# Depthwise-convolution taps of the later prompt tiles moved from the Vector engine to the Scalar engine, with a new schedule and a new second staging buffer

A Trainium2 kernel in raw Bass, reviewed for correctness before it was run.

## The reference

~~~python
import math
import jax, jax.numpy as jnp
from jax import lax
import numpy as np
D_MODEL = 1024
BATCH = 1
SEQ = 512
DEPTH = 1
DEC_BATCH = 8
DEC_SEQ = 4
PAST_LEN = 1024
PAGE_SIZE = 128
D_CONV = D_MODEL // 2
CONV_W = 31
N_HEADS = 16
HEAD_DIM = D_MODEL // N_HEADS
N_KV_HEADS = 4
KV_GROUP = N_HEADS // N_KV_HEADS
IDX_HEADS = 8
IDX_DIM = 64
TOPK_MAX = 256
Q_BLOCK = 128
ROPE_THETA = 500000.0
ROPE_FRAC = 4
PEER_HEADS = 8
PEER_NKEYS = 128
PEER_N_EXPERTS = PEER_NKEYS * PEER_NKEYS
PEER_DQ = 128
PEER_TOPK = 16
PEER_BLOCK = 128
ALPHA = (2.0 * DEPTH) ** 0.25
BETA = (8.0 * DEPTH) ** -0.25
LN_EPS = 1e-5
kernel_name = 'gated_conformer_dsa_peer_decoder_step'
def _proj_layout():
    sizes = (2 * D_CONV, N_HEADS * HEAD_DIM, N_KV_HEADS * HEAD_DIM, N_KV_HEADS * HEAD_DIM,
             IDX_HEADS * IDX_DIM, IDX_DIM, IDX_HEADS, D_MODEL, D_MODEL)
    pts, acc = [], 0
    for s in sizes[:-1]:
        acc += s
        pts.append(acc)
    return sizes, pts
def layer_norm(x, g, b):
    xf = x.astype(jnp.float32)
    mu = jnp.mean(xf, axis=-1, keepdims=True)
    var = jnp.mean(jnp.square(xf - mu), axis=-1, keepdims=True)
    return ((xf - mu) * lax.rsqrt(var + LN_EPS) * g + b).astype(x.dtype)
def partial_rope(x, pos):
    d = x.shape[-1]
    r = d // ROPE_FRAC
    half = r // 2
    inv = jnp.power(ROPE_THETA, -jnp.arange(half, dtype=jnp.float32) / half)
    ang = pos.astype(jnp.float32)[:, None] * inv
    cos = jnp.cos(ang)[:, None, :]
    sin = jnp.sin(ang)[:, None, :]
    x1 = x[..., :half].astype(jnp.float32)
    x2 = x[..., half:r].astype(jnp.float32)
    rot = jnp.concatenate([x1 * cos - x2 * sin, x2 * cos + x1 * sin], axis=-1)
    return jnp.concatenate([rot.astype(x.dtype), x[..., r:]], axis=-1)
def glu(z):
    a, b = jnp.split(z, 2, axis=-1)
    return a * jax.nn.sigmoid(b)
def project_inputs(x, pos, w_in):
    N, T, _ = x.shape
    _, pts = _proj_layout()
    z = jnp.einsum('ntd,dc->ntc', x, w_in)
    glu_in, q, k, v, qi, ki, wi, g_conv, g_attn = jnp.split(z, pts, axis=-1)
    u = glu(glu_in)
    q = partial_rope(q.reshape(N, T, N_HEADS, HEAD_DIM), pos)
    k = partial_rope(k.reshape(N, T, N_KV_HEADS, HEAD_DIM), pos)
    v = v.reshape(N, T, N_KV_HEADS, HEAD_DIM)
    qi = partial_rope(qi.reshape(N, T, IDX_HEADS, IDX_DIM), pos)
    ki = partial_rope(ki[:, :, None, :], pos)[:, :, 0, :]
    return u, q, k, v, qi, ki, wi, g_conv, g_attn
def conformer_conv(u, prev, conv_w, conv_b, conv_ln_g, conv_ln_b, w_conv_out):
    full = jnp.concatenate([prev, u], axis=1)
    y = lax.conv_general_dilated(full, conv_w[:, None, :], window_strides=(1,), padding='VALID',
                                 dimension_numbers=('NWC', 'WIO', 'NWC'),
                                 feature_group_count=D_CONV) + conv_b
    y = jax.nn.silu(layer_norm(y, conv_ln_g, conv_ln_b))
    out = jnp.einsum('ntc,cd->ntd', y, w_conv_out)
    return out, full[:, -(CONV_W - 1):]
def indexer_scores(qi, wi, ki):
    s = jax.nn.relu(jnp.einsum('nqhd,nld->nqhl', qi, ki).astype(jnp.float32))
    w = wi.astype(jnp.float32) * (IDX_HEADS * IDX_DIM) ** -0.5
    return jnp.einsum('nqh,nqhl->nql', w, s)
def select_keys(score, qpos, topk):
    kpos = jnp.arange(score.shape[-1], dtype=jnp.int32)
    adm = kpos[None, None, :] <= qpos[None, :, None]
    top_s, idx = lax.top_k(jnp.where(adm, score, -jnp.inf), topk)
    return idx, jnp.isfinite(top_s)
def sparse_attend(q, ks, vs, valid):
    N, tq = q.shape[:2]
    qg = q.reshape(N, tq, N_KV_HEADS, KV_GROUP, HEAD_DIM)
    s = jnp.einsum('nqhgd,nqkhd->nqhgk', qg, ks).astype(jnp.float32) * HEAD_DIM ** -0.5
    s = jnp.where(valid[:, :, None, None, :], s, -jnp.inf)
    p = jax.nn.softmax(s, axis=-1)
    o = jnp.einsum('nqhgk,nqkhd->nqhgd', p.astype(vs.dtype), vs)
    return o.reshape(N, tq, N_HEADS * HEAD_DIM)
_gather_rows = jax.vmap(lambda a, i: jnp.take(a, i, axis=0))
def attn_prompt(q, k, v, qi, ki, wi):
    N, T = q.shape[:2]
    topk = min(TOPK_MAX, T // 4)
    nb = T // Q_BLOCK
    pos = jnp.arange(T, dtype=jnp.int32)
    def blocks(a):
        return a.reshape((N, nb, Q_BLOCK) + a.shape[2:]).swapaxes(0, 1)
    def body(xs):
        qb, qib, wib, pb = xs
        idx, valid = select_keys(indexer_scores(qib, wib, ki), pb, topk)
        return sparse_attend(qb, _gather_rows(k, idx), _gather_rows(v, idx), valid)
    o = lax.map(body, (blocks(q), blocks(qi), blocks(wi), pos.reshape(nb, Q_BLOCK)))
    return o.swapaxes(0, 1).reshape(N, T, N_HEADS * HEAD_DIM)
def attn_sample(q, k_new, v_new, qi, ki_new, wi, cache_k, cache_v, cache_kidx, page_table):
    N, tq = q.shape[:2]
    past = page_table.shape[1] * PAGE_SIZE
    L = past + tq
    topk = min(TOPK_MAX, L // 4)
    ki_past = cache_kidx[page_table].reshape(N, past, IDX_DIM)
    ki_all = jnp.concatenate([ki_past, ki_new.astype(ki_past.dtype)], axis=1)
    qpos = past + jnp.arange(tq, dtype=jnp.int32)
    idx, valid = select_keys(indexer_scores(qi, wi, ki_all), qpos, topk)
    in_past = (idx < past)[..., None, None]
    pidx = jnp.minimum(idx, past - 1)
    n_idx = jnp.arange(N, dtype=jnp.int32)[:, None, None]
    phys = page_table[n_idx, pidx // PAGE_SIZE]
    slot = pidx % PAGE_SIZE
    nidx = jnp.clip(idx - past, 0, tq - 1)
    ks = jnp.where(in_past, cache_k[phys, slot], _gather_rows(k_new, nidx))
    vs = jnp.where(in_past, cache_v[phys, slot], _gather_rows(v_new, nidx))
    return sparse_attend(q, ks, vs, valid)
def peer_ffn(x2, peer_w_query, peer_keys1, peer_keys2, peer_u, peer_v):
    n = x2.shape[0]
    qh = jnp.einsum('nd,dhk->nhk', x2, peer_w_query)
    q1, q2 = qh[..., :PEER_DQ // 2], qh[..., PEER_DQ // 2:]
    s1 = jnp.einsum('nhk,hmk->nhm', q1, peer_keys1).astype(jnp.float32)
    s2 = jnp.einsum('nhk,hmk->nhm', q2, peer_keys2).astype(jnp.float32)
    t1, i1 = lax.top_k(s1, PEER_TOPK)
    t2, i2 = lax.top_k(s2, PEER_TOPK)
    cand = (t1[..., :, None] + t2[..., None, :]).reshape(n, PEER_HEADS, PEER_TOPK * PEER_TOPK)
    cidx = (i1[..., :, None] * PEER_NKEYS + i2[..., None, :]).reshape(n, PEER_HEADS, PEER_TOPK * PEER_TOPK)
    ts, j = lax.top_k(cand, PEER_TOPK)
    eidx = jnp.take_along_axis(cidx, j, axis=-1)
    g = jax.nn.softmax(ts, axis=-1)
    u = peer_u[eidx]
    v = peer_v[eidx]
    a = jax.nn.gelu(jnp.einsum('nd,nhed->nhe', x2, u).astype(jnp.float32), approximate=False)
    return jnp.einsum('nhe,nhed->nd', (g * a).astype(v.dtype), v)
def merge_and_channel_mix(x, conv_out, attn_out, g_conv, g_attn, w_out, ln1_g, ln1_b,
                          peer_w_query, peer_keys1, peer_keys2, peer_u, peer_v, ln2_g, ln2_b, blocked):
    m = jax.nn.sigmoid(g_conv) * conv_out + jax.nn.sigmoid(g_attn) * attn_out
    h = layer_norm(ALPHA * x + jnp.einsum('ntd,de->nte', m, w_out), ln1_g, ln1_b)
    N, T, D = h.shape
    h2 = h.reshape(N * T, D)
    fn = lambda hb: peer_ffn(hb, peer_w_query, peer_keys1, peer_keys2, peer_u, peer_v)
    if blocked:
        f = lax.map(fn, h2.reshape(-1, PEER_BLOCK, D)).reshape(N * T, D)
    else:
        f = fn(h2)
    return layer_norm(ALPHA * h + f.reshape(N, T, D), ln2_g, ln2_b)
def setup_inputs(seed: int = 0) -> dict:
    key = jax.random.key(seed)
    ks = jax.random.split(key, 24)
    n_pages = PAST_LEN // PAGE_SIZE
    n_used = DEC_BATCH * n_pages
    n_pool = n_used + max(1, n_used // 4)
    nrm = lambda k, shape: jax.random.normal(k, shape, dtype=jnp.float32)
    sizes, _ = _proj_layout()
    col_scale = jnp.concatenate([jnp.full((s,), sc, dtype=jnp.float32) for s, sc in
                                 zip(sizes, (1.0, 1.0, 1.0, BETA, 1.0, 1.0, 1.0, 1.0, 1.0))])
    page_table = jax.random.permutation(ks[0], n_pool)[:n_used].reshape(DEC_BATCH, n_pages).astype(jnp.int32)
    return {
        'x_prompt': nrm(ks[1], (BATCH, SEQ, D_MODEL)),
        'x_sample': nrm(ks[2], (DEC_BATCH, DEC_SEQ, D_MODEL)),
        'cache_k': nrm(ks[3], (n_pool, PAGE_SIZE, N_KV_HEADS, HEAD_DIM)),
        'cache_v': nrm(ks[4], (n_pool, PAGE_SIZE, N_KV_HEADS, HEAD_DIM)) * BETA,
        'cache_kidx': nrm(ks[5], (n_pool, PAGE_SIZE, IDX_DIM)),
        'state_conv': nrm(ks[6], (DEC_BATCH, CONV_W - 1, D_CONV)) * 0.5,
        'page_table': page_table,
        'w_in': nrm(ks[7], (D_MODEL, sum(sizes))) * D_MODEL ** -0.5 * col_scale,
        'conv_w': nrm(ks[8], (CONV_W, D_CONV)) * CONV_W ** -0.5,
        'conv_b': nrm(ks[9], (D_CONV,)) * 0.01,
        'conv_ln_g': 1.0 + 0.05 * nrm(ks[10], (D_CONV,)),
        'conv_ln_b': 0.01 * nrm(ks[11], (D_CONV,)),
        'w_conv_out': nrm(ks[12], (D_CONV, D_MODEL)) * D_CONV ** -0.5 * BETA,
        'w_out': nrm(ks[13], (D_MODEL, D_MODEL)) * D_MODEL ** -0.5 * BETA,
        'ln1_g': 1.0 + 0.05 * nrm(ks[14], (D_MODEL,)),
        'ln1_b': 0.01 * nrm(ks[15], (D_MODEL,)),
        'peer_w_query': nrm(ks[16], (D_MODEL, PEER_HEADS, PEER_DQ)) * D_MODEL ** -0.5,
        'peer_keys1': nrm(ks[17], (PEER_HEADS, PEER_NKEYS, PEER_DQ // 2)) * (PEER_DQ // 2) ** -0.5,
        'peer_keys2': nrm(ks[18], (PEER_HEADS, PEER_NKEYS, PEER_DQ // 2)) * (PEER_DQ // 2) ** -0.5,
        'peer_u': nrm(ks[19], (PEER_N_EXPERTS, D_MODEL)) * D_MODEL ** -0.5,
        'peer_v': nrm(ks[20], (PEER_N_EXPERTS, D_MODEL)) * BETA,
        'ln2_g': 1.0 + 0.05 * nrm(ks[21], (D_MODEL,)),
        'ln2_b': 0.01 * nrm(ks[22], (D_MODEL,)),
    }
def reference(x_prompt, x_sample, cache_k, cache_v, cache_kidx, state_conv, page_table,
              w_in, conv_w, conv_b, conv_ln_g, conv_ln_b, w_conv_out, w_out, ln1_g, ln1_b,
              peer_w_query, peer_keys1, peer_keys2, peer_u, peer_v, ln2_g, ln2_b):
    yp, ys = x_prompt, x_sample
    for _ in range(DEPTH):
        T = yp.shape[1]
        pos_p = jnp.arange(T, dtype=jnp.int32)
        u, q, k_p, v_p, qi, kidx_p, wi, gc, ga = project_inputs(yp, pos_p, w_in)
        prev0 = jnp.zeros((yp.shape[0], CONV_W - 1, D_CONV), u.dtype)
        conv_o, conv_p = conformer_conv(u, prev0, conv_w, conv_b, conv_ln_g, conv_ln_b, w_conv_out)
        attn_o = attn_prompt(q, k_p, v_p, qi, kidx_p, wi)
        yp = merge_and_channel_mix(yp, conv_o, attn_o, gc, ga, w_out, ln1_g, ln1_b, peer_w_query,
                                   peer_keys1, peer_keys2, peer_u, peer_v, ln2_g, ln2_b, True)
        past = page_table.shape[1] * PAGE_SIZE
        pos_s = past + jnp.arange(ys.shape[1], dtype=jnp.int32)
        u, q, k_s, v_s, qi, kidx_s, wi, gc, ga = project_inputs(ys, pos_s, w_in)
        conv_o, conv_s = conformer_conv(u, state_conv.astype(u.dtype), conv_w, conv_b, conv_ln_g,
                                        conv_ln_b, w_conv_out)
        attn_o = attn_sample(q, k_s, v_s, qi, kidx_s, wi, cache_k, cache_v, cache_kidx, page_table)
        ys = merge_and_channel_mix(ys, conv_o, attn_o, gc, ga, w_out, ln1_g, ln1_b, peer_w_query,
                                   peer_keys1, peer_keys2, peer_u, peer_v, ln2_g, ln2_b, False)
    return (yp, ys, k_p, v_p, kidx_p, conv_p, k_s, v_s, kidx_s, conv_s)
_drawn_inputs = setup_inputs
def setup_inputs(seed=0):
    import zlib
    import numpy as np
    out = dict(_drawn_inputs(seed))
    spreads = {}
    factors = {'conv_b': 4.539, 'conv_ln_b': 6.29, 'ln2_b': 5.67}
    for name, (base, spread) in spreads.items():
        noise = np.random.default_rng([zlib.crc32(name.encode()), seed]).standard_normal(out[name].shape)
        drawn = base * np.exp(spread * noise) if base else spread * noise
        out[name] = __import__('jax').numpy.asarray(drawn.astype(out[name].dtype))
    for name, factor in factors.items():
        out[name] = (out[name] * factor).astype(out[name].dtype)
    return out
~~~

## The kernel before

This version passed the check below.

Parts that the change does not touch are left out, as marked.

~~~python
from contextlib import ExitStack
import itertools
import numpy as np
import concourse.bass as bass
from concourse import mybir
F32 = mybir.dt.float32
U32 = mybir.dt.uint32
I32 = mybir.dt.int32
ALU = mybir.AluOpType
ACT = mybir.ActivationFunctionType
AX = mybir.AxisListType
P = 128
D_MODEL = 1024
SEQ = 512
N_TILES = SEQ // P
DEC_BATCH, DEC_SEQ = 8, 4
N_SAMPLE = DEC_BATCH * DEC_SEQ
N_TOKENS = SEQ + N_SAMPLE
PAST_LEN, PAGE = 1024, 128
N_PAGES = PAST_LEN // PAGE
N_POOL = 80
D_CONV, CONV_W = 512, 31
N_HEADS, HEAD_DIM, N_KV = 16, 64, 4
KV_GROUP = N_HEADS // N_KV
D_KV = N_KV * HEAD_DIM
IDX_HEADS, IDX_DIM = 8, 64
ROPE_THETA, ROPE_DIM = 500000.0, 16
TOPK_PROMPT = min(256, SEQ // 4)
L_SAMPLE = PAST_LEN + DEC_SEQ
TOPK_SAMPLE = min(256, L_SAMPLE // 4)
PEER_HEADS, PEER_NKEYS, PEER_DQ, PEER_TOPK = 8, 128, 128, 16
SLOTS = PEER_HEADS * PEER_TOPK
ALPHA = 2.0 ** 0.25
LN_EPS = 1e-5
ATT_SCALE = HEAD_DIM ** -0.5
IDX_SCALE = (IDX_HEADS * IDX_DIM) ** -0.5
KC = D_MODEL // P
CC = D_CONV // P
MASKED = -1.0e30
TAKEN = -3.0e38
TAKEN_LIMIT = -2.0e38
Z_A, Z_B = 0, D_CONV
Z_Q = Z_B + D_CONV
Z_K = Z_Q + N_HEADS * HEAD_DIM
Z_QI = Z_K + D_KV
Z_KI = Z_QI + IDX_HEADS * IDX_DIM
Z_V = Z_KI + IDX_DIM
Z_WI = Z_V + D_KV
Z_GC = Z_WI + IDX_HEADS
Z_GA = Z_GC + D_MODEL
Z_COLS = Z_GA + D_MODEL
N_ROT = (Z_V - Z_Q) // HEAD_DIM
HEAD_AT = [(2 * (i // 8) + i % 2) * KV_GROUP + i // 2 % KV_GROUP for i in range(N_HEADS)]
BLK = 512
N_BLK = Z_COLS // BLK
BLK_REST = Z_COLS - N_BLK * BLK
PLACES, W_PLACES, END_PLACES = 11, 6, 8
QUAD, N_QUADS, LONE = 32, 4, 2
CONV_PARAMS = CONV_W + 3
QB = 2 * DEC_SEQ
HALF = P // 2
DEC_PAIRS = DEC_BATCH // 2
S_HEADS = PEER_HEADS // 4
# ... lines 64 to 66 left out
def _build(nc, io, ctx):
# ... lines 68 to 78 left out
    def sb(name, cols, parts=P, dt=F32):
        return ctx.enter_context(nc.sbuf_tensor(name, [parts, cols], dt))
# ... lines 81 to 91 left out
    N_PAIRS, IDX_PAIRS, KV_PAIRS = N_HEADS // 2, IDX_HEADS // 2, N_KV // 2
# ... lines 93 to 100 left out
    soft = soft_score[:, 0:2048]
    score = soft_score[:, 2048:2560]
    bias = soft_score[:, 2560:3072]
    conv_n = bias
    conv_acc = sb("conv_acc", D_CONV)
    causal = conv_acc
    U_COLS = CC * (P + CONV_W - 1)
# ... lines 108 to 121 left out
    bank = [ctx.enter_context(nc.psum_tensor(f"bank{i}", [P, BLK], F32)) for i in range(4)]
    acc = ctx.enter_context(nc.psum_tensor("acc", [P, D_MODEL], F32))
    wide = ctx.enter_context(nc.psum_tensor("wide", [P, D_MODEL], F32))
    s_bank = bank[0:2]
    t_bank = bank[2:4]
    zs = nc.dram_tensor("z_rows", (N_TILES + 1, P, Z_COLS), F32, kind="Internal").ap()
    att_s = nc.dram_tensor("att_sample", (N_KV, N_SAMPLE, D_KV), F32, kind="Internal").ap()
    h_s = nc.dram_tensor("h_sample", (N_SAMPLE, D_MODEL), F32, kind="Internal").ap()
    N_HALVES = 2 * N_BLK + 1
# ... lines 131 to 135 left out
    W_SLOTS = 4
# ... lines 137 to 140 left out
    COLS_W = 2 * QUAD - 1
    lone = z_stage_b[:, 0:LONE * N_QUADS * COLS_W].rearrange("p (r j n) -> p r j n", r=LONE, j=N_QUADS)
    wco = w_conv_out[:, :].rearrange("p (c n) -> p c n", c=CC)
    wou = w_out[:, :].rearrange("p (c n) -> p c n", c=KC)
    wqu = w_query[:, :].rearrange("p (c n) -> p c n", c=KC)
    pk = peer_keys[:, :].rearrange("p (h n) -> p h n", h=PEER_HEADS)
    cp = conv_p[:, :].rearrange("p (c n) -> p c n", c=CC)
    kT3 = kT[:, :].rearrange("p (h n) -> p h n", h=KV_PAIRS)
    v3 = vrows[:, :].rearrange("p (t n) -> p t n", t=N_TILES)
    qT3 = qT[:, :].rearrange("p (h n) -> p h n", h=N_PAIRS)
    qiT3 = qiT[:, :].rearrange("p (h n) -> p h n", h=IDX_PAIRS)
    sc2 = soft[:, 0:2 * SEQ].rearrange("p (b n) -> p b n", b=2)
    pt2 = soft[:, 2 * SEQ:4 * SEQ].rearrange("p (b n) -> p b n", b=2)
    ln_gb = soft[:, :].rearrange("p (b n) -> p b n", b=2)
    uT3 = uT[:, :].rearrange("p (c n) -> p c n", c=CC)
    ca3 = conv_acc[:, :].rearrange("p (c n) -> p c n", c=CC)
    cy3 = ca3
    conv_T3 = queries[:, 1024:1536].rearrange("p (c n) -> p c n", c=CC)
    stage_1 = z_stages[:, BLK:2 * BLK]
    scaled_of = (stage_1.rearrange("p (c n) -> p c n", c=CC), score.rearrange("p (c n) -> p c n", c=CC))
    aT3 = actT[:, :].rearrange("p (c n) -> p c n", c=KC)
    ring = rings[:, :].rearrange("p (r n) -> p r n", r=PLACES)
    ln2_ring, y_ring = ring[:, END_PLACES:END_PLACES + 2, :], ring[:, END_PLACES + 2, :]
    ln2_soft = soft_score[:, 1024:3072].rearrange("p (b n) -> p b n", b=2)
    sk_s = zt[:, 0:512].rearrange("p (h s n) -> p h s n", h=S_HEADS, s=2)
    sk = zt[:, 0:2048].rearrange("p (h s n) -> p h s n", h=PEER_HEADS, s=2)
    cand = zt[:, 2048:4096].rearrange("p (h n) -> p h n", h=PEER_HEADS)
    onehot = queries[:, 0:2 * PEER_TOPK * PEER_TOPK]
    qhT = queries[:, 512:1536].rearrange("p (h n) -> p h n", h=PEER_HEADS)
    top_v = actT[:, 0:256].rearrange("p (h s n) -> p h s n", h=PEER_HEADS, s=2)
    top_i = actT[:, 256:512].bitcast(U32).rearrange("p (h s n) -> p h s n", h=PEER_HEADS, s=2)
    top_if = actT[:, 512:768].rearrange("p (h s n) -> p h s n", h=PEER_HEADS, s=2)
    c_val = small[:, 512:640]
    c_idx = small[:, 640:768].bitcast(U32)
    c_row = actT[:, 768:800]
# ... lines 176 to 195 left out
    logits = small[:, 256:384]
    z_bank = [acc[:, 0:BLK], acc[:, BLK:], wide[:, 0:BLK], wide[:, BLK:]]
    q_rows = zt[:, Z_GC:Z_GC + D_MODEL]
    key_bank = [*t_bank, *s_bank]
    def sem(name):
        return ctx.enter_context(nc.semaphore(name))
# ... lines 202 to 316 left out
    K_COLS = L_SAMPLE
    KV_COLS = PAST_LEN * D_KV // P
# ... lines 319 to 359 left out
    S_T = N_TILES
    block = ctx.enter_context(nc.Block())
    GROUPS = 6
    LAST = N_TILES - 1
    Q_SLOTS = SLOTS // 4
    MIXED_FROM, SLOT_US, LANDING, LANDING_MIXED = 580.0, 1.4, 9.0, 13.0
    EARLY_V, SLOW_U = (5 * P // 8, P // 4, P // 4, P // 4), 24
# ... lines 367 to 392 left out
    FETCHES = list(fetches())
# ... lines 394 to 407 left out
    CLOCK_T = ((0.0, 0.0), (0.012, 10.0), (0.02, 12.0), (0.05, 22.0), (0.09, 36.0), (0.2, 75.0), (0.48, 160.0),
# ... lines 409 to 411 left out
    CLOCK_S = ((0.0, 0.0), (0.04, 32.0), (0.21, 68.0), (0.48, 190.0), (0.84, 288.0), (1.18, 333.0), (1.3, 348.0))
# ... lines 413 to 424 left out
    N_TARGETS = N_TILES
# ... lines 426 to 431 left out
    SKIPPED = {4: (0, Z_QI - 4 * BLK), 5: (Z_KI - 5 * BLK, BLK)}
# ... lines 433 to 446 left out
    Z_EARLY = 7 * BLK
# ... lines 448 to 451 left out
    AT_IDX, AT_TOPK, AT_ATT, AT_TAIL, AT_PEER = 0.05, 0.09, 0.20, 0.48, 0.71
    AT_S_SUM, AT_S_TOPK, AT_S_ATT, AT_S_TAIL, AT_S_END = 0.04, 0.21, 0.48, 0.84, 1.18
    S_ROUNDS, S_PER_ROUND = 2, 4
    S_IDX_STEP = (AT_S_TOPK - AT_S_SUM) / S_ROUNDS
    S_ATT_STEP = (AT_S_TAIL - AT_S_ATT) / (DEC_PAIRS + 0.2)
# ... lines 457 to 464 left out
    def homes():
        last, landed, age, order = [None] * PLACES, [0] * PLACES, [0] * PLACES, None
        n_free, n_end = 3 * P // 4, [f for _, f in FETCHES].index(("v", LAST, 0))
        for n, (_, f) in enumerate(FETCHES):
            if n < n_free:
                place = W_PLACES + n % (PLACES - W_PLACES)
            elif n < n_end:
                place = (n - n_free) % PLACES
            else:
                order = order or sorted(range(END_PLACES), key=lambda p: age[p])
                place = order[(n - n_end) % END_PLACES]
            landed[place] += 16
            yield f, (place, landed[place], last[place])
            last[place], age[place] = f, n
    HOMES = dict(homes())
    def heads_routed(t, n=None):
        return t * PEER_HEADS + (n or (S_HEADS if t == S_T else PEER_HEADS))
    def place_of(t):
        return 1 if t == S_T else t % 2
    def conv_at(x, n):
        return x if n == P else AT_S_TOPK + 0.04 + (x - AT_TAIL) * 2.5
    def tap_at(k):
        return AT_ATT + 0.004 + 0.126 * k / CONV_W
    def taps_before(t):
        return (t - 1) * CONV_W
    def tail_at(x, n):
        return x if n == P else AT_S_TAIL + (x - 0.54) * (AT_S_END - AT_S_TAIL) / (1.0 - 0.54)
    def quarter_rows(q):
        return slice(N_SAMPLE * q, N_SAMPLE * (q + 1))
    def quarter_cols(q, at=0):
        return slice(at + D_KV * q, at + D_KV * (q + 1))
    class Strand:
        def __init__(self, pieces):
            self.pieces = pieces
            self.at = next(pieces, None)
        def step(self):
            self.at = next(self.pieces, None)
    def merge(*pieces):
        strands = [Strand(iter(x)) for x in pieces]
        while any(x.at is not None for x in strands):
            x = min((x for x in strands if x.at is not None), key=lambda x: x.at)
            yield x.at
            x.step()
    def run(*pieces):
        for _ in merge(*pieces):
            pass
    @block.sync
    def _(sp):
# ... lines 513 to 555 left out
        def front(t):
# ... lines 557 to 565 left out
            if t == LAST:
                sp.wait_ge(u_ready, t + 1)
                sp.dma_start(io["conv_prompt"], zt[P - (CONV_W - 1):P, Z_A:Z_A + D_CONV]).then_inc(rows_out, 16)
            yield 0.31 if t == 0 else 0.03
            sp.wait_ge(roped, t + 1)
# ... lines 571 to 611 left out
        def front_sample():
# ... lines 613 to 631 left out
            sp.dma_start(io["conv_sample"][:, CONV_W - 1 - DEC_SEQ:, :],
                         zt[0:n, Z_A:Z_A + D_CONV]).then_inc(rows_out, 16)
            sp.dma_start(io["conv_sample"][:, 0:CONV_W - 1 - DEC_SEQ, :],
                         io["state_conv"][:, DEC_SEQ:, :]).then_inc(rows_out, 16)
# ... lines 636 to 759 left out
    def _(act):
# ... lines 761 to 802 left out
        def gates(t, n):
            act.wait_ge(z_loaded, loads_of(t))
            nc.scalar.activation(zt[0:n, Z_B:Z_B + D_CONV], zt[0:n, Z_B:Z_B + D_CONV], ACT.Sigmoid).then_inc(sig_b, 1)
            if t not in (1, S_T):
                merge_gates(t, n)
# ... lines 808 to 822 left out
                act.wait_ge(summed, sums_before(u - 1))
            nc.scalar.copy(eT[u % 2][:, 0:n], t_bank[1][:, 0:n]).then_inc(eT_ready, 1)
        def deviation(number, n):
            act.wait_ge(var_ready, number + 1)
            nc.scalar.activation(rstd[0:n, :], mean_var[0:n, 1:2], ACT.Sqrt).then_inc(std_ready, 1)
        def conv(t, n):
            yield conv_at(0.487, n)
            deviation(2 * t, n)
            yield conv_at(0.50, n)
            act.wait_ge(conv_t2, t + 1)
            for c in range(CC):
                last = nc.scalar.activation(cy3[:, c, 0:n], t_bank[1][:, c * P:c * P + n], ACT.Silu,
                                            scale=cp[:, c, CONV_W + 1:CONV_W + 2],
                                            bias=cp[:, c, CONV_W + 2:CONV_W + 3])
            last.then_inc(conv_act, 1)
        def convolved(t):
            yield tap_at(CONV_W) + 0.005
            act.wait_ge(tap_added, taps_before(t + 1))
            act.wait_ge(idx_mm, idx_before(t + 1))
            for c in range(CC):
                last = nc.scalar.activation(conv_T3[:, c, :], wide[:, BLK + c * P:BLK + (c + 1) * P], ACT.Identity,
                                            bias=cp[:, c, CONV_W:CONV_W + 1])
            last.then_inc(conv_done, 1)
        def tail(t, n):
            quarters = lambda x: x[:, :].rearrange("p (c n) -> p c n", c=4)[:, :, 0:n]
            for r in range(2):
                yield tail_at(0.552 + 0.003 * r, n)
                act.wait_ge(m_trans, 2 * t + r + 1)
                nc.scalar.copy(aT3[:, 4 * r:4 * r + 4, 0:n], quarters(t_bank[r])).then_inc(m_copied, 1)
            yield tail_at(0.622, n)
            act.wait_ge(out_mm, t + 1)
            deviation(2 * t + 1, n)
# ... lines 855 to 875 left out
            nc.scalar.activation(g_of[t % 2][:, :], logits[:, :], ACT.Exp).then_inc(exp_ready, 1)
        def attention(t, lo, hi):
            seen, per = (t + 1) * P, heads_per_group(t, N_HEADS)
            n_groups, before = N_HEADS // per, att_before(t)
            step = (hi - lo) / n_groups
            def exp(g):
                act.wait_ge(maxed, before + g + 1)
                for k in range(per):
                    at, cols = g * per + k, slice(k * seen, (k + 1) * seen)
                    o = HEAD_AT[head_of(g, k, per)]
                    last = nc.scalar.activation(sc2[:, g % 2, cols], sc2[:, g % 2, cols], ACT.Exp,
                                                bias=neg_max[:, at:at + 1], scale=ATT_SCALE,
                                                accum_out=row_sum[:, o:o + 1])
                last.then_inc(exped, 1)
# ... lines 890 to 900 left out
        def front(t):
# ... lines 902 to 904 left out
            if t == 0:
                yield 0.02
                copy_group(0, uT3[:, :, CONV_W - 1:], t_view[1])
                yield 0.315
                copy_group(1, kT3[:, :, here], t_view[0][:, 0:KV_PAIRS])
                yield 0.318
                copy_group(2, kiT[:, here], t_bank[1][:, 0:P])
                for g in range(2):
                    yield 0.322 + 0.004 * g
                    copy_group(3 + g, qT3[:, 4 * g:4 * g + 4, :], t_view[g])
                yield from attention(t, 0.34, 0.47)
            else:
                yield 0.012
                gates(t, P)
                yield 0.025
                transposed_indices(t - 1, P)
                copy_group(first, kT3[:, :, here], t_view[0][:, 0:KV_PAIRS])
                copy_group(first + 1, kiT[:, here], t_bank[1][:, 0:P])
                yield 0.03
                copy_group(first + 2, qiT3[:, :, :], t_view[0])
                for g in range(2):
                    yield 0.035 + 0.004 * g
                    copy_group(first + 3 + g, qT3[:, 4 * g:4 * g + 4, :], t_view[1 - g])
                chain.link(nc.scalar.copy(uT3[:, :, 0:CONV_W - 1], uT3[:, :, P:P + CONV_W - 1]))
                copy_group(first + 5, uT3[:, :, CONV_W - 1:], t_view[1])
                yield 0.045
                keep_values(t)
                yield from merge(itertools.chain(rectified(t), attention(t, AT_ATT, AT_TAIL)), convolved(t))
                if t == 1:
                    yield AT_TAIL + 0.002
                    merge_gates(t, P)
            yield from conv(t, P)
            yield from tail(t, P)
        def rectified(t):
            seen, per = (t + 1) * P, heads_per_group(t, IDX_HEADS)
            for g in range(IDX_HEADS // per):
                yield AT_IDX + 0.005 * per * g + 0.001
                act.wait_ge(idx_mm, idx_before(t) + g + 1)
                if g >= 2:
                    act.wait_ge(idx_used, (t - 1) * IDX_HEADS + per * (g - 1))
                nc.scalar.activation(sc2[:, g % 2, 0:per * seen], s_bank[g % 2][:, 0:per * seen],
                                     ACT.Relu).then_inc(idx_relu, 1)
        def front_sample():
# ... lines 948 to 962 left out
            act.wait_ge(transposed, base + 5)
            for c in range(CC):
                last = nc.scalar.copy(smp_uT[:, c, :, CONV_W - 1:],
                                      t_bank[0][:, c * n:(c + 1) * n].rearrange("p (b q) -> p b q", b=DEC_BATCH))
# ... lines 967 to 969 left out
            for g in range(N_KV):
                heads = smp_bias_of[:, :, N_HEADS * g:N_HEADS * (g + 1)].rearrange("p b (q h) -> p b q h", q=DEC_SEQ)
                last = nc.scalar.copy(heads, smp_e[:, :, 0:DEC_SEQ].unsqueeze(3).to_broadcast(
                    [n, DEC_BATCH, DEC_SEQ, KV_GROUP]))
            last.then_inc(s_qbd, 1)
# ... lines 975 to 1090 left out
    def _(pe):
# ... lines 1092 to 1139 left out
        def indices_T(u, n):
# ... lines 1141 to 1147 left out
            else:
                nc.tensor.transpose(t_bank[1][:, 0:n], eidx_f[0:n, :], ident[0:n, 0:n]).then_inc(e_trans, 1)
        def transpose_group(dst, parts, n, width):
            for i, part in enumerate(parts):
# ... lines 1152 to 1168 left out
        def halves_sample(src, done):
            for i in range(2):
                nc.tensor.transpose(t_bank[i][:, 0:P], src[:, i * P:(i + 1) * P], ident[:, :]).then_inc(done, 1)
        def tail_sample():
            t, n = S_T, N_SAMPLE
# ... lines 1174 to 1212 left out
        def conv(t, n):
            yield conv_at(0.482, n)
            pe.wait_ge(conv_done, t + 1)
            for c in range(CC):
                last = nc.tensor.transpose(t_bank[0][0:n, c * P:(c + 1) * P],
                                           conv_T3[:, c, :] if 0 < t < S_T else ca3[:, c, :] if t == 0 else smp_acc[:, c, :],
                                           ident[:, :])
            last.then_inc(conv_t, 1)
            yield conv_at(0.497, n)
            pe.wait_ge(conv_normed, t + 1)
            for c in range(CC):
                last = nc.tensor.transpose(t_bank[1][:, c * P:c * P + n], conv_n[0:n, c * P:(c + 1) * P],
                                           ident[0:n, 0:n])
            last.then_inc(conv_t2, 1)
            yield conv_at(0.507, n)
# ... lines 1228 to 1234 left out
            if n == P:
                yield from product(wide, n, cy3, wco, CC, conv_mm, conv_at(0.51, n), conv_at(0.537, n))
            else:
                yield from product_sample(wide, cy3, wco, CC, conv_mm, conv_at(0.51, n), conv_at(0.52, n))
        def tail(t, n):
            yield tail_at(0.549, n)
# ... lines 1241 to 1244 left out
            if t == 0:
                pe.wait_ge(weights_in["w_out"], 16)
            yield from product(wide, n, aT3, wou, KC, out_mm, tail_at(0.56, n), tail_at(0.618, n))
            yield tail_at(0.638, n)
            pe.wait_ge(h_ready, t + 1)
# ... lines 1250 to 1261 left out
                last.then_inc(pq_mm, 1)
            yield tail_at(0.692, n)
            pe.wait_ge(pq_copied, 2 * t + 2)
            halves(q_rows, n, q_trans)
            yield tail_at(0.70, n)
            pe.wait_ge(q_copied, 2 * t + 2)
            for j in range(4):
                rows = slice(64 * (j % 2), 64 * (j % 2) + 64)
                for i in range(4):
                    hd = 4 * (j // 2) + i
                    last = nc.tensor.matmul(key_bank[j][0:n, i * PEER_NKEYS:(i + 1) * PEER_NKEYS], qhT[rows, hd, 0:n],
                                            pk[rows, hd, :], start=True, stop=True)
                last.then_inc(key_mm, 1)
        def added_taps(t):
            for k in range(CONV_W):
                yield tap_at(k) + 0.003
                if k == 0:
                    if t == 1:
                        pe.wait_ge(z_copied_b, N_TARGETS * (N_BLK + 1))
                    else:
                        pe.wait_ge(h_ready, t)
                pe.wait_ge(tap_scaled, taps_before(t) + k + 1)
                nc.tensor.matmul(wide[:, BLK:], ident[:, :], scaled_of[k % 2].rearrange("p c n -> p (c n)"),
                                 start=(k == 0), stop=(k == CONV_W - 1), skip_group_check=True).then_inc(tap_added, 1)
        def index_products(t):
            seen, per = (t + 1) * P, heads_per_group(t, IDX_HEADS)
            half_rows = [slice(HEAD_DIM * r, HEAD_DIM * (r + 1)) for r in range(2)]
            for g in range(IDX_HEADS // per):
                yield AT_IDX + 0.005 * per * g
                if g >= 2:
                    pe.wait_ge(idx_relu, idx_before(t) + g - 1)
                for k in range(per):
                    h = head_of(g, k, per)
                    last = nc.tensor.matmul(s_bank[g % 2][:, k * seen:(k + 1) * seen],
                                            qiT3[half_rows[h % 2], h // 2, :], kiT[half_rows[h % 2], 0:seen],
                                            start=True, stop=True)
                last.then_inc(idx_mm, 1)
        def front(t):
            first = groups_before(t)
            pairs = lambda col, k: [zt[:, col + P * i:col + P * (i + 1)] for i in range(k)]
            def index_keys():
                ki = zt[:, Z_KI:Z_KI + IDX_DIM]
                nc.tensor.matmul(t_bank[1][IDX_DIM:P, 0:P], ki, ident[:, :], start=True, stop=True)
                transpose_group(t_bank[1], [ki], P, IDX_DIM)
            if t == 0:
                yield 0.01
                pe.wait_ge(u_ready, 1)
                transpose_group(t_bank[1], pairs(Z_A, CC), P, P)
                yield 0.31
                pe.wait_ge(roped, 1)
# ... lines 1312 to 1315 left out
                for g in range(2):
                    yield 0.318 + 0.004 * g
                    pe.wait_ge(t_copied, 2 + g)
                    transpose_group(t_bank[g], pairs(Z_Q + 4 * P * g, 4), P, P)
                yield from attention(t, 0.33, 0.34, 0.47)
            else:
                yield 0.02
# ... lines 1323 to 1335 left out
                pe.wait_ge(t_copied, first + 4)
                transpose_group(t_bank[1], pairs(Z_A, CC), P, P)
                yield from merge(itertools.chain(index_products(t), attention(t, AT_TOPK, AT_ATT, AT_TAIL)), added_taps(t))
            yield from conv(t, P)
            yield from tail(t, P)
        def attention(t, at, lo, hi):
            before = att_before(t)
            half_rows = [slice(HEAD_DIM * r, HEAD_DIM * (r + 1)) for r in range(2)]
# ... lines 1344 to 1391 left out
        def front_sample():
# ... lines 1393 to 1418 left out
            pe.wait_ge(s_wi, 1)
            nc.tensor.matmul(wide[:, BLK:BLK + n], smp_wi, ident[0:n, 0:n], start=True, stop=True).then_inc(s_wit, 1)
            nc.tensor.matmul(t_bank[1][0:n, 0:DEC_SEQ], ident[0:n, 0:n], smp_causal, start=True, stop=False,
                             skip_group_check=True)
# ... lines 1423 to 1467 left out
            for p in range(DEC_PAIRS):
# ... lines 1469 to 1471 left out
                for dst, lo in ((t_bank[1], 0), (wide, 4)):
# ... lines 1473 to 1475 left out
                    last.then_inc(s_pt, 1)
                nc.tensor.transpose(t_bank[0][0:DEC_SEQ, P:2 * P], smp_p[:, PAST_LEN:], ident[:, :]).then_inc(s_pt, 1)
                if p + 1 < DEC_PAIRS:
                    yield at + 0.5 * S_ATT_STEP
# ... lines 1480 to 1494 left out
        def weights_T(v):
# ... lines 1496 to 1508 left out
            else:
                nc.tensor.transpose(acc_v[:, 0:P], w_v, ident[:, :]).then_inc(w_trans, 1)
            pe.wait_ge(alpha_ready, 1)
            pe.wait_ge(wT_ready, v + 1)
# ... lines 1513 to 1550 left out
    def _(dve):
        chains = [Chain(dve, x) for x in dve_chain]
        ln2 = Chain(dve, ln2_chain)
        V = nc.vector
# ... lines 1555 to 1596 left out
        def conv(t, n):
            chain = chains[t]
            yield conv_at(0.485, n)
            dve.wait_ge(conv_t, t + 1)
            norm(chain, conv_n, t_bank[0], n, D_CONV, 2 * t).then_inc(conv_normed, 1)
            yield conv_at(0.54, n)
            if t:
# ... lines 1604 to 1653 left out
        def routing(t, tokens_here):
# ... lines 1655 to 1659 left out
            for hd in range(heads):
# ... lines 1661 to 1683 left out
                chain.link(V.max_index(c_idx[0:n, lo + 8:lo + 16], c_val[0:n, lo + 8:lo + 16], s))
                both = lambda x: x[0:n, :].rearrange("p (k s) -> p k s", s=2)
                chain.mark(V.tensor_scalar(both(c_rowu)[:, :, 0], c_idx[0:n, lo:lo + 16], 4, None,
                                           ALU.logical_shift_right))
# ... lines 1688 to 1690 left out
                rows, pairs = 2 * PEER_TOPK, onehot[0:n, :].rearrange("p (x j) -> p x j", j=PEER_TOPK)
                chain.link(V.tensor_tensor(pairs, c_row[0:n, :].unsqueeze(2).to_broadcast([n, rows, PEER_TOPK]),
                                           iota16[0:n, :].unsqueeze(1).to_broadcast([n, rows, PEER_TOPK]),
                                           ALU.is_equal))
                by_slot = onehot[0:n, :].rearrange("p (k x) -> p k x", k=PEER_TOPK)
                numbers = top_if[0:n, hd].rearrange("p s j -> p (s j)")
                chain.link(V.tensor_tensor(by_slot, by_slot,
                                           numbers.unsqueeze(1).to_broadcast([n, PEER_TOPK, rows]), ALU.mult))
                chain.link(V.tensor_reduce(c_found[0:n, :], pairs, AX.X, ALU.add))
                if hd == 0 and t:
# ... lines 1701 to 1704 left out
            yield tail_at(0.985, tokens_here)
            by_head = lambda x: x[:, 0:heads * PEER_TOPK].rearrange("p (h k) -> p h k", h=heads)
            val3 = by_head(c_val)
            V.tensor_tensor(by_head(logits), val3, val3[:, :, 0:1].to_broadcast([P, heads, PEER_TOPK]),
                            ALU.subtract).then_inc(logits_ready, 1)
            yield tail_at(0.99, tokens_here)
# ... lines 1711 to 1713 left out
            chain.link(V.reciprocal(g_inv[:, 0:heads], g_sum[:, 0:heads]))
            V.tensor_tensor(g3, g3, g_inv[:, 0:heads].unsqueeze(2).to_broadcast([P, heads, PEER_TOPK]),
                            ALU.mult).then_inc(gated, 1)
        def taps(t, lo, hi):
            chain, last = chains[t], [0] * CC
            for k in range(CONV_W):
                yield lo + (hi - lo) * k / CONV_W
                if k == 0:
                    dve.wait_ge(t_copied, 1 if t == 0 else groups_before(t) + GROUPS)
                for c in range(CC):
                    src = uT3[:, c, k:k + P]
                    if k == 0:
                        ins = V.tensor_scalar(ca3[:, c, :], src, cp[:, c, 0:1], cp[:, c, CONV_W:CONV_W + 1], ALU.mult,
                                              ALU.add)
                    else:
                        chain.until(last[c])
                        ins = V.scalar_tensor_tensor(ca3[:, c, :], src, cp[:, c, k:k + 1], ca3[:, c, :], ALU.mult,
                                                     ALU.add)
                    last[c] = chain.mark(ins)
            chain.until(max(last))
        def scaled_taps(t):
            for k in range(CONV_W):
                yield tap_at(k)
                if k == 0:
                    dve.wait_ge(t_copied, groups_before(t) + GROUPS)
                    if t == 1:
                        dve.wait_ge(z_stored_b[1], blocks_stored(N_BLK + 1, 1))
                if taps_before(t) + k >= 2:
                    dve.wait_ge(tap_added, taps_before(t) + k - 1)
                V.tensor_tensor(scaled_of[k % 2], uT3[:, :, k:k + P], cp[:, :, k:k + 1].to_broadcast([P, CC, P]),
                                ALU.mult).then_inc(tap_scaled, 1)
        def attention(t, lo, hi):
            seen, per = (t + 1) * P, heads_per_group(t, N_HEADS)
            n_groups, before = N_HEADS // per, att_before(t)
            step, chain = (hi - lo) / n_groups, chains[t]
            for g in range(n_groups):
                yield lo + (g - 0.5) * step
                if g >= 2:
                    dve.wait_ge(p_trans, before + g - 1)
                dve.wait_ge(qk_mm, before + g + 1)
                for k in range(per):
                    h, cols = g * per + k, slice(k * seen, (k + 1) * seen)
                    m = chain.mark(V.tensor_tensor_reduce(out=sc2[:, g % 2, cols], in0=s_bank[g % 2][:, cols],
                                                          in1=bias[:, 0:seen], scale=1.0, scalar=TAKEN, op0=ALU.add,
                                                          op1=ALU.max, accum_out=row_max[:, h:h + 1]))
                chain.until(m)
                heads = slice(g * per, (g + 1) * per)
                V.tensor_scalar(neg_max[:, heads], row_max[:, heads], -ATT_SCALE, None, ALU.mult).then_inc(maxed, 1)
        def attention_0(t):
# ... lines 1763 to 1765 left out
            turn(chains[t], P, Z_KI, 1).then_inc(roped, 1)
            yield from attention(t, 0.34, 0.47)
        def front(t):
            seen, per = (t + 1) * P, heads_per_group(t, N_HEADS)
            n_groups, before = N_HEADS // per, att_before(t)
            chain = chains[t]
            if t == 0:
# ... lines 1773 to 1776 left out
                gated_rows(P)
                yield from merge(taps(t, 0.03, 0.34), attention_0(t))
                V.nop().then_inc(conv_done, 1)
            else:
                yield 0.012
                rotate(t, P)
                yield AT_IDX
                chain.link(V.tensor_scalar(wi_s[:, :], zt[:, Z_WI:Z_WI + IDX_HEADS], IDX_SCALE, None, ALU.mult))
                per_idx = heads_per_group(t, IDX_HEADS)
                for x in range(IDX_HEADS):
                    yield AT_IDX + 0.005 * x + 0.002
                    g, k = x // per_idx, x % per_idx
                    h = head_of(g, k, per_idx)
                    dve.wait_ge(idx_relu, idx_before(t) + g + 1)
                    V.scalar_tensor_tensor(score[:, 0:seen], sc2[:, g % 2, k * seen:(k + 1) * seen], wi_s[:, h:h + 1],
                                           causal[:, 0:seen] if x == 0 else score[:, 0:seen], ALU.mult,
                                           ALU.add).then_inc(idx_used, 1)
                    dve.wait_ge(idx_used, (t - 1) * IDX_HEADS + x + 1)
                yield from take_top(chain, score[:, 0:seen], TOPK_PROMPT // 8, AT_TOPK + 0.005, AT_ATT - 0.01)
                chain.link(V.tensor_scalar(bias[:, 0:seen], score[:, 0:seen], TAKEN_LIMIT, MASKED, ALU.is_gt, ALU.mult))
                chain.link(V.tensor_tensor(bias[:, 0:seen], bias[:, 0:seen], causal[:, 0:seen], ALU.add))
                yield from merge(attention(t, AT_ATT, AT_TAIL), scaled_taps(t))
            yield AT_TAIL + 0.001
            dve.wait_ge(pv_mm, before + n_groups)
            chain.link(V.reciprocal(row_inv[:, :], row_sum[:, :]))
            V.tensor_tensor(zt[:, Z_Q:Z_Q + D_MODEL].rearrange("p (h d) -> p h d", h=N_HEADS),
                            wide[:, :].rearrange("p (h d) -> p h d", h=N_HEADS),
                            row_inv[:, :].unsqueeze(2).to_broadcast([P, N_HEADS, HEAD_DIM]),
                            ALU.mult).then_inc(att_ready, 1)
            yield from conv(t, P)
            yield from tail(t, P)
        def front_sample():
            n, chain = N_SAMPLE, chains[S_T]
            yield 0.0
            dve.wait_ge(z_loaded, loads_of(S_T))
            V.tensor_copy(smp_wi.rearrange("p (k h q) -> p k h q", k=S_PER_ROUND, h=IDX_HEADS),
                          zt[0:n, Z_WI:Z_WI + IDX_HEADS].unsqueeze(1).unsqueeze(3).to_broadcast(
                              [n, S_PER_ROUND, IDX_HEADS, DEC_SEQ])).then_inc(s_wi, 1)
            rotate(S_T, n)
# ... lines 1816 to 1819 left out
            for r in range(S_ROUNDS):
                V.scalar_tensor_tensor(smp_wb[r], wide[:, BLK:BLK + n], IDX_SCALE, smp_sel[:, r, :], ALU.mult,
                                       ALU.mult).then_inc(s_wsel, 1)
            dve.wait_ge(t_copied, groups_before(N_TILES) + 5)
            for x in range(2 * DEC_SEQ):
                c, q = x // DEC_SEQ * 2, x % DEC_SEQ
                yield AT_S_SUM + 0.01 + x * 0.05 * S_IDX_STEP
                chain.link(V.tensor_tensor(smp_taps, smp_uT[:, c:c + 2, :, q:q + CONV_W],
                                           cp[:, c:c + 2, 0:CONV_W].unsqueeze(2).to_broadcast([P, 2, DEC_BATCH, CONV_W]),
                                           ALU.mult))
                chain.link(V.tensor_reduce(smp_acc3[:, c:c + 2, :, q], smp_taps, AX.X, ALU.add))
            V.tensor_tensor(smp_acc, smp_acc, cp[:, :, CONV_W:CONV_W + 1].to_broadcast([P, CC, n]),
                            ALU.add).then_inc(conv_done, 1)
            yield AT_S_TOPK
            dve.wait_ge(s_idx_sum, S_ROUNDS)
            chain.mark(V.tensor_copy(smp_score[:, 0:2 * BLK], wide[0:n, :]))
            chain.link(V.tensor_copy(smp_score[:, 2 * BLK:], t_bank[1][0:n, 0:DEC_SEQ]))
            V.nop().then_inc(s_summed_out, 1)
            yield from merge(conv(S_T, n),
                             (take_top(chain, smp_score, TOPK_SAMPLE // 8, AT_S_TOPK + 0.001, AT_S_ATT - 0.02)))
            chain.link(V.tensor_scalar(smp_score, smp_score, TAKEN_LIMIT, MASKED, ALU.is_gt, ALU.mult))
            new = smp_score[:, PAST_LEN:]
            V.tensor_tensor(new, new, smp_causal, ALU.add).then_inc(s_bias, 1)
            V.tensor_copy(same_token.rearrange("p (q n) -> p q n", q=N_QUADS),
                          quarter.unsqueeze(1).to_broadcast([P, N_QUADS, n])).then_inc(s_same, 1)
            def maximum(b):
                dve.wait_ge(s_qk, b + 1)
# ... lines 1847 to 1853 left out
            for p in range(DEC_PAIRS):
# ... lines 1855 to 1863 left out
                if p:
                    dve.wait_ge(s_rows, 128 * p)
                V.tensor_scalar(smp_o, wide[:, BLK:BLK + D_KV], smp_stat[:, 9:10], None, ALU.mult).then_inc(s_o, 1)
            yield AT_S_TAIL
            dve.wait_ge(scratch_in, 16 * N_KV)
# ... lines 1869 to 1911 left out
        dve.wait_ge(consts_in, 64)
        V.tensor_scalar(alpha_id, ident[:, :], ALPHA, None, ALU.mult).then_inc(alpha_ready, 1)
        run(*(timed(front(t), t) for t in range(N_TILES)), timed(front_sample(), S_T), mixer(),
            *(finish(t, ln2_soft, soft[:, 0:D_MODEL]) for t in range(LAST - 1)),
# ... lines 1916 to 1926 left out
def kernel(**inputs):
# ... lines 1928 to 1961 left out
    arrays = {
# ... lines 1963 to 1982 left out
        "iota16": np.tile(np.arange(PEER_TOPK, dtype=f), (P, 1)),
        "quarter": np.tile(np.eye(N_SAMPLE, dtype=f), (4, 1)),
# ... lines 1985 to 2008 left out
    for name, array in arrays.items():
        io[name] = nc.dram_tensor(name, array.shape, mybir.dt.from_np(array.dtype), kind="ExternalInput").ap()
    for name, shape in outputs.items():
        io[name] = nc.dram_tensor(name, shape, F32, kind="ExternalOutput").ap()
# ... lines 2013 to 2027 left out
~~~

## The change

For prompt tiles 2 and 3, the 31 scaled copies of the convolution input are now produced by ScalarE activations with a per-channel scale instead of one VectorE multiply per tap. They run during the indexer and top-k phase, from about 0.047 to 0.21 of the tile, so VectorE is free for the top-k and the attention maxima. `score` is busy in that window, so the odd taps are staged in the used-up `Z_B` columns of `zt`, while even taps keep `stage_1`. Tile 1 keeps its old engine, tap times and buffers, and TensorE still sums the taps through the identity into `wide[:, BLK:]`.

~~~diff
--- before.py
+++ after.py
@@ -156,9 +156,11 @@
     ca3 = conv_acc[:, :].rearrange("p (c n) -> p c n", c=CC)
     cy3 = ca3
     conv_T3 = queries[:, 1024:1536].rearrange("p (c n) -> p c n", c=CC)
     stage_1 = z_stages[:, BLK:2 * BLK]
-    scaled_of = (stage_1.rearrange("p (c n) -> p c n", c=CC), score.rearrange("p (c n) -> p c n", c=CC))
+    by_channels = lambda x: x.rearrange("p (c n) -> p c n", c=CC)
+    scaled_1 = (by_channels(stage_1), by_channels(score))
+    scaled_later = (by_channels(stage_1), by_channels(zt[:, Z_B:Z_B + D_CONV]))
     aT3 = actT[:, :].rearrange("p (c n) -> p c n", c=KC)
     ring = rings[:, :].rearrange("p (r n) -> p r n", r=PLACES)
     ln2_ring, y_ring = ring[:, END_PLACES:END_PLACES + 2, :], ring[:, END_PLACES + 2, :]
     ln2_soft = soft_score[:, 1024:3072].rearrange("p (b n) -> p b n", b=2)
@@ -482,10 +484,12 @@
     def place_of(t):
         return 1 if t == S_T else t % 2
     def conv_at(x, n):
         return x if n == P else AT_S_TOPK + 0.04 + (x - AT_TAIL) * 2.5
-    def tap_at(k):
-        return AT_ATT + 0.004 + 0.126 * k / CONV_W
+    def tap_at(t, k):
+        return AT_ATT + 0.004 + 0.126 * k / CONV_W if t == 1 else 0.047 + 0.163 * k / CONV_W
+    def scaled_of(t, k):
+        return (scaled_1 if t == 1 else scaled_later)[k % 2]
     def taps_before(t):
         return (t - 1) * CONV_W
     def tail_at(x, n):
         return x if n == P else AT_S_TAIL + (x - 0.54) * (AT_S_END - AT_S_TAIL) / (1.0 - 0.54)
@@ -834,10 +838,19 @@
                 last = nc.scalar.activation(cy3[:, c, 0:n], t_bank[1][:, c * P:c * P + n], ACT.Silu,
                                             scale=cp[:, c, CONV_W + 1:CONV_W + 2],
                                             bias=cp[:, c, CONV_W + 2:CONV_W + 3])
             last.then_inc(conv_act, 1)
+        def scaled_taps(t):
+            for k in range(CONV_W):
+                yield tap_at(t, k)
+                if taps_before(t) + k >= 2:
+                    act.wait_ge(tap_added, taps_before(t) + k - 1)
+                for c in range(CC):
+                    last = nc.scalar.activation(scaled_of(t, k)[:, c, :], uT3[:, c, k:k + P], ACT.Copy,
+                                                scale=cp[:, c, k:k + 1])
+                last.then_inc(tap_scaled, 1)
         def convolved(t):
-            yield tap_at(CONV_W) + 0.005
+            yield tap_at(t, CONV_W) + 0.012
             act.wait_ge(tap_added, taps_before(t + 1))
             act.wait_ge(idx_mm, idx_before(t + 1))
             for c in range(CC):
                 last = nc.scalar.activation(conv_T3[:, c, :], wide[:, BLK + c * P:BLK + (c + 1) * P], ACT.Identity,
@@ -928,9 +941,10 @@
                 chain.link(nc.scalar.copy(uT3[:, :, 0:CONV_W - 1], uT3[:, :, P:P + CONV_W - 1]))
                 copy_group(first + 5, uT3[:, :, CONV_W - 1:], t_view[1])
                 yield 0.045
                 keep_values(t)
-                yield from merge(itertools.chain(rectified(t), attention(t, AT_ATT, AT_TAIL)), convolved(t))
+                yield from merge(itertools.chain(rectified(t), attention(t, AT_ATT, AT_TAIL)),
+                                 itertools.chain(scaled_taps(t) if t >= 2 else iter(()), convolved(t)))
                 if t == 1:
                     yield AT_TAIL + 0.002
                     merge_gates(t, P)
             yield from conv(t, P)
@@ -1273,16 +1287,16 @@
                                             pk[rows, hd, :], start=True, stop=True)
                 last.then_inc(key_mm, 1)
         def added_taps(t):
             for k in range(CONV_W):
-                yield tap_at(k) + 0.003
+                yield tap_at(t, k) + (0.003 if t == 1 else 0.008)
                 if k == 0:
                     if t == 1:
                         pe.wait_ge(z_copied_b, N_TARGETS * (N_BLK + 1))
                     else:
                         pe.wait_ge(h_ready, t)
                 pe.wait_ge(tap_scaled, taps_before(t) + k + 1)
-                nc.tensor.matmul(wide[:, BLK:], ident[:, :], scaled_of[k % 2].rearrange("p c n -> p (c n)"),
+                nc.tensor.matmul(wide[:, BLK:], ident[:, :], scaled_of(t, k).rearrange("p c n -> p (c n)"),
                                  start=(k == 0), stop=(k == CONV_W - 1), skip_group_check=True).then_inc(tap_added, 1)
         def index_products(t):
             seen, per = (t + 1) * P, heads_per_group(t, IDX_HEADS)
             half_rows = [slice(HEAD_DIM * r, HEAD_DIM * (r + 1)) for r in range(2)]
@@ -1732,16 +1746,16 @@
                     last[c] = chain.mark(ins)
             chain.until(max(last))
         def scaled_taps(t):
             for k in range(CONV_W):
-                yield tap_at(k)
+                yield tap_at(t, k)
                 if k == 0:
                     dve.wait_ge(t_copied, groups_before(t) + GROUPS)
                     if t == 1:
                         dve.wait_ge(z_stored_b[1], blocks_stored(N_BLK + 1, 1))
                 if taps_before(t) + k >= 2:
                     dve.wait_ge(tap_added, taps_before(t) + k - 1)
-                V.tensor_tensor(scaled_of[k % 2], uT3[:, :, k:k + P], cp[:, :, k:k + 1].to_broadcast([P, CC, P]),
+                V.tensor_tensor(scaled_of(t, k), uT3[:, :, k:k + P], cp[:, :, k:k + 1].to_broadcast([P, CC, P]),
                                 ALU.mult).then_inc(tap_scaled, 1)
         def attention(t, lo, hi):
             seen, per = (t + 1) * P, heads_per_group(t, N_HEADS)
             n_groups, before = N_HEADS // per, att_before(t)
@@ -1794,9 +1808,9 @@
                     dve.wait_ge(idx_used, (t - 1) * IDX_HEADS + x + 1)
                 yield from take_top(chain, score[:, 0:seen], TOPK_PROMPT // 8, AT_TOPK + 0.005, AT_ATT - 0.01)
                 chain.link(V.tensor_scalar(bias[:, 0:seen], score[:, 0:seen], TAKEN_LIMIT, MASKED, ALU.is_gt, ALU.mult))
                 chain.link(V.tensor_tensor(bias[:, 0:seen], bias[:, 0:seen], causal[:, 0:seen], ALU.add))
-                yield from merge(attention(t, AT_ATT, AT_TAIL), scaled_taps(t))
+                yield from merge(attention(t, AT_ATT, AT_TAIL), scaled_taps(t) if t == 1 else iter(()))
             yield AT_TAIL + 0.001
             dve.wait_ge(pv_mm, before + n_groups)
             chain.link(V.reciprocal(row_inv[:, :], row_sum[:, :]))
             V.tensor_tensor(zt[:, Z_Q:Z_Q + D_MODEL].rearrange("p (h d) -> p h d", h=N_HEADS),
~~~

## The check

The check is the build for the chip, then a run in the instruction-level simulator with its race detector on. The run must end, and the outputs must be finite and agree with the reference within bounds. The ways it can end:

A. it passes
B. a data race: two accesses to the same memory (SBUF, PSUM or DRAM) that nothing orders, a PSUM bank conflict among them
C. a semaphore race: a wait that different increments can meet, or an increment or clear that is not ordered with a wait and can change what the wait sees
D. deadlock or hang: instructions wait on each other for ever, whether the build finds the cycle, the simulator stops, or the run times out
E. NaN or inf turns up in an output or on the way
F. wrong values: finite, but they differ from the reference by more than the check allows
G. a read of memory that was never written or still holds another tile's data, or an access out of bounds
H. the build refuses the kernel: no space, an operand or instruction that the hardware rules do not allow, or a check of the builder such as low-precision accumulation
I. the chip stops the program with an error

## The review, before the run

**Staging buffers.** `scaled_of(t, k)` alternates by `k % 2`. ACT waits `tap_added >= taps_before(t) + k - 1`, so tap k-2 has been consumed before its buffer is rewritten.
- `CONV_W` is odd, so tap 30 of tile t-1 and tap 0 of tile t both use `stage_1`. For t=2, k=0 the wait is only 30, which leaves the 31st tap uncovered.
- ACT's own `convolved(1)` earlier waited `tap_added >= taps_before(2)` = 31, which closes this. Tile 3 is closed the same way by 62.

**`zt[:, Z_B:...]` as a buffer.** ACT's sigmoid writes it and VectorE's gating reads it. The gated rows then go through the PE transpose, and ACT waits for that transpose in `copy_group(first + 5, ...)` before any tap. The next `zt` load and the `sk` writes come long after `conv_done`. Safe.

**`score`.** For t >= 2 PE no longer reads it, so the top-k owns it in that window. Safe.

**`wide[:, BLK:]`.** The taps now start at 0.055 instead of about 0.207.
- `pe.wait_ge(h_ready, t)` covers the previous tile's layer-norm read.
- PE passed `pq_copied` in the previous tail, but the query product is held in `s_bank`, not there.
- `convolved` finishes near 0.222, before the second half of attention needs the bank.

**`conv_T3`.** It appears to alias the indexer queries. `act.wait_ge(idx_mm, idx_before(t + 1))` is kept.

**Semaphores.** `tap_scaled` now has two producers: VectorE for counts 1–31 and ACT for 32–93. ACT's first increment follows `tap_added >= 31`, so the producers are ordered and the counts match PE's `taps_before(t) + k + 1`.

**Deadlock.** ACT tap k sits at 0.047+0.00526k. PE tap k-2 sits at 0.0445+0.00526k, and PE tap k at 0.055+0.00526k. The last PE tap is at about 0.2127, before `convolved` at 0.222. Every dependency points forward in emission time.

**Instruction form.** A Copy with a `[P,1]` scale and fp32 operands computes the same product. Accumulation order is unchanged. No new SBUF is allocated.

**Least trusted: `uT3` on ACT.** The old VectorE code began each tile with `dve.wait_ge(t_copied, groups_before(t) + GROUPS)`. The new ACT `scaled_taps` has no such wait.
- ACT itself writes `uT3[:, :, CONV_W - 1:]` in `copy_group(first + 5, ...)`. After `keep_values(t)`, tap 0 reads `uT3[:, c, 0:128]`, of which columns 30–127 come from that copy.
- For t=2, k=0 the only wait is `tap_added >= 30`, and for k=1 it is 31. Both were met in tile 1, so neither says anything about the copy just issued.
- From k=2 the count 32 implies that ACT's tap 0 completed, and therefore the copy. Taps 0 and 1 are uncovered.

Program order on one engine does not make a write visible to the next read. The Trainium skill's VectorE page reports stale same-engine reads without a semaphore, and a ScalarE accumulator read by the next operation behaves the same way.

This kernel respects that rule elsewhere. `chain.until(m)` precedes `neg_max`, and `dve.wait_ge(idx_used, ...)` follows each score update. On ACT, the preceding `uT3` shift is wrapped in `chain.link(...)`. The link covers only the shift, not the group copy after it.

A wait hidden inside `copy_group` or `keep_values` would save this. The visible use of `copy_group`, which counts `t_copied` for other engines, makes that unlikely. The repair is `act.wait_ge(t_copied, groups_before(t) + GROUPS)` before tap 0.

Chances: A 0.30, B 0.60, C 0.02, D 0.02, E 0.01, F 0.02, G 0.01, H 0.02, I 0.00.

Forecast: B

## The result

The version failed with a data race.

~~~text
RaceCondition: Single-core race (core 0)
READ(uah) without proper synchronization with prior op WRITE(uah) which is Activation instruction #284, but this READ is only synchronized with Activation instructions through #283.
Prior Instruction I-7981 : ACT TensorCopy wait:S[transposed]>=17 out=[dt.float32@uah_set+30:[[2680, 128], [158, 4], [1, 128]]] in=[dt.float32@bank3_set:[[512, 128], [1, 512]]]  update:S[t_copied]++1
Current Instruction I-7985 : ACT Activation wait:S[tap_added]>=30 out=[dt.float32@z_stages_set+512:[[1024, 128], [1, 128]]] in=[dt.float32@uah_set:[[2680, 128], [1, 128]], 0, dt.float32@conv_p_set:[[136, 128], [1, 1]], 0] func=ActivationFunctionType.Copy 
~~~

## The repair

A later version passed the same check. Against the failing version:

~~~diff
--- before.py
+++ after.py
@@ -836,18 +836,20 @@
             act.wait_ge(conv_t2, t + 1)
             for c in range(CC):
                 last = nc.scalar.activation(cy3[:, c, 0:n], t_bank[1][:, c * P:c * P + n], ACT.Silu,
                                             scale=cp[:, c, CONV_W + 1:CONV_W + 2],
                                             bias=cp[:, c, CONV_W + 2:CONV_W + 3])
             last.then_inc(conv_act, 1)
         def scaled_taps(t):
             for k in range(CONV_W):
                 yield tap_at(t, k)
+                if k == 0:
+                    act.wait_ge(t_copied, groups_before(t) + GROUPS)
                 if taps_before(t) + k >= 2:
                     act.wait_ge(tap_added, taps_before(t) + k - 1)
                 for c in range(CC):
                     last = nc.scalar.activation(scaled_of(t, k)[:, c, :], uT3[:, c, k:k + P], ACT.Copy,
                                                 scale=cp[:, c, k:k + 1])
                 last.then_inc(tap_scaled, 1)
         def convolved(t):
             yield tap_at(t, CONV_W) + 0.012
             act.wait_ge(tap_added, taps_before(t + 1))
~~~

## Why

**The fault.** Moving the taps of tiles 2 and 3 to ScalarE dropped the wait that had ordered them after the copy that fills `uT3`. In the old version VectorE's `scaled_taps` made the taps and opened each tile with `dve.wait_ge(t_copied, groups_before(t) + GROUPS)`. The new ACT `scaled_taps` waits only on `tap_added`.

**The order of events.** In `front(t)` for t >= 2, ACT shifts the 30 halo columns under `chain.link(...)`. It then runs `copy_group(first + 5, uT3[:, :, CONV_W - 1:], t_view[1])`, calls `keep_values(t)`, and enters the merge that begins the taps. Nothing in the printed lines between that copy and tap 0 waits for the copy to finish.

**The arithmetic.** `tap_added>=30` in the message places the trip. The code waits for `taps_before(t) + k - 1`; t = 2 gives `taps_before(2)` = 31, and k = 0 gives 30. That is tap 0 of tile 2. The destination, `z_stages_set+512`, is `stage_1`, channel chunk c = 0.

The prior instruction waits for `transposed` >= 17. Tile 0 issues five copy groups and tile 1 six, so tile 2's `first` is 11 and its last group is number 16, the seventeenth. Its output starts at element 30, which is `CONV_W - 1`, and covers 128 columns in each of four chunks of 158. The read covers columns 0 to 127 of the first chunk, so the two overlap in columns 30 to 127.

The count 30 comes from tile 1, and ACT had already passed 31 in `convolved(1)`. It therefore says nothing about a copy issued in tile 2. The tool agrees: the read is ordered with Activation instructions through #283, while the write is #284.

By the code, the same gap holds for the other chunks of tap 0, for tap 1 (count 31, also reached in tile 1), and for the start of tile 3, where tap 0 waits for 61. The run stopped at the first report, so these are not run.

**The repair.** It adds two lines: `if k == 0:` and `act.wait_ge(t_copied, groups_before(t) + GROUPS)`. For tile 2 the value is 11 + 6 = 17, the count reached when the copy named in the message completes. Tile 3 waits for 23. The copy's own increment signals its completion and the wait precedes the tile's first tap activation, so every tap of the tile follows the write. This is a cure, not a way of silencing the check: it restores the dependency the VectorE version had. It cannot block itself, because ACT issues the copy before the wait.

The printed repair changes nothing else, and the repaired version passed. So the second staging buffer in `zt`, the new tap times, the earlier use of `wide[:, BLK:]` and the handover of `tap_scaled` between engines needed no change for this check.

**What is not settled.** The bodies of `copy_group` and `keep_values` are left out, and so is what establishes the order through #283; the linked halo shift is a likely candidate. Whether taps from k = 2 on would have been reported is not run.

## On a chip

Harm on a chip is possible but not shown. The Trainium skill's VectorE page measures stale reads on trn2 between consecutive operations of one engine without a semaphore, but its tensor-copy case is on VectorE and its only ScalarE case is an accumulator output used as the next operation's scale; it also finds that one intervening VectorE operation removes the effect. Here the call `keep_values(t)`, whose body is left out, stands between the copy and the first tap, so whether ScalarE would read stale `uT3` columns rests on nothing shown.

## The review in hindsight

The review forecast B and named the cause, the place and the repair. The deciding step was to ask what the old VectorE loop had waited for, then evaluate the replacement with numbers: "For t=2, k=0 the only wait is `tap_added >= 30`, and for k=1 it is 31. Both were met in tile 1". It also saw that the linked halo shift did not cover the group copy after it. The tool's wait value, offset 30 and `t_copied` update match that reading, and its proposed line is the one the repair adds.

One statement was not put to the test: "From k=2 the count 32 implies that ACT's tap 0 completed, and therefore the copy." That rests on in-order completion on ScalarE; the tool's wording, which counts Activation instructions "through #283", fits it, but no run tested it. It did not affect the forecast.

## What to carry to other kernels

When work moves from one engine to another, list every wait the old engine performed for it and find each one again on the new engine. A wait that crossed engines does not become superfluous merely because producer and consumer become the same engine: here the race detector rejected a ScalarE read of what an earlier ScalarE copy wrote, and waiting on that copy's own semaphore cured it. For each wait that remains, compute its value on the first trip and ask whether an earlier tile already satisfied it.
